# A change to a kernel

A Trainium2 kernel in raw Bass. Each change is traced through the code before it is run; then its result is given, and at the end why.

## The inputs

From the reference program:

~~~python
D_MODEL = 2048
BATCH = 1
SEQ = 256
DEPTH = 1
ATT_HEAD_DIM = 128
ATT_HEADS_PER_GROUP = 8
DILATION_GROUPS = ((128, 1), (512, 4), (2048, 16))
N_ATT_GROUPS = len(DILATION_GROUPS)
ATT_GROUP_WIDTH = ATT_HEADS_PER_GROUP * ATT_HEAD_DIM
ROPE_DIM = ATT_HEAD_DIM // 4
ROPE_THETA = 500000.0
ATT_BLOCK = 128
RET_HEADS = 8
RET_QK_DIM = D_MODEL // 16
RET_V_DIM = 2 * RET_QK_DIM
RET_CHUNK = 128
RET_ROT_BASE = 10000.0
N_EXPERT_GROUPS = 4
EXPERTS_PER_GROUP = 8
N_EXPERTS = N_EXPERT_GROUPS * EXPERTS_PER_GROUP
TOP_K = 2
EXPERT_HIDDEN = D_MODEL // 4
MOE_BLOCK = 128
ALPHA = (2.0 * DEPTH) ** 0.25
BETA = (8.0 * DEPTH) ** -0.25
LN_EPS = 1e-5
NEG_INF = -1e30
IN_SPLITS = (N_ATT_GROUPS * ATT_GROUP_WIDTH,) * 3 + (RET_HEADS * RET_QK_DIM,) * 2 + (RET_HEADS * RET_V_DIM,) * 2 + (D_MODEL,) * 2
IN_WIDTH = sum(IN_SPLITS)
kernel_name = "hybrid_dilated_attn_retention_hmoe_deepnorm"
_drawn_inputs = setup_inputs
def setup_inputs(seed: int = 0) -> dict:
    key = jax.random.key(seed)
    ks = jax.random.split(key, 17)
    f32 = jnp.float32
    L, D = DEPTH, D_MODEL
    nrm = lambda k, shape, scale: jax.random.normal(k, shape, f32) * scale
    return {
        "x": nrm(ks[0], (BATCH, SEQ, D), 1.0),
        "positions": jnp.broadcast_to(jnp.arange(SEQ, dtype=jnp.int32), (BATCH, SEQ)),
        "w_in": nrm(ks[1], (L, D, IN_WIDTH), D ** -0.5),
        "w_branch_attn": nrm(ks[2], (L, ATT_GROUP_WIDTH, D), ATT_GROUP_WIDTH ** -0.5),
        "w_branch_ret": nrm(ks[3], (L, RET_HEADS * RET_V_DIM, D), (RET_HEADS * RET_V_DIM) ** -0.5),
        "w_out": nrm(ks[4], (L, D, D), BETA * D ** -0.5),
        "ln1_scale": 1.0 + nrm(ks[5], (L, D), 0.02),
        "ln1_bias": nrm(ks[6], (L, D), 0.02),
        "w_group_router": nrm(ks[7], (L, D, N_EXPERT_GROUPS), D ** -0.5),
        "b_group_router": nrm(ks[8], (L, N_EXPERT_GROUPS), 0.01),
        "w_expert_router": nrm(ks[9], (L, N_EXPERT_GROUPS, D, EXPERTS_PER_GROUP), D ** -0.5),
        "b_expert_router": nrm(ks[10], (L, N_EXPERT_GROUPS, EXPERTS_PER_GROUP), 0.01),
        "w_expert_gate": nrm(ks[11], (L, N_EXPERTS, D, EXPERT_HIDDEN), D ** -0.5),
        "w_expert_up": nrm(ks[12], (L, N_EXPERTS, D, EXPERT_HIDDEN), D ** -0.5),
        "w_expert_down": nrm(ks[13], (L, N_EXPERTS, EXPERT_HIDDEN, D), BETA * EXPERT_HIDDEN ** -0.5),
        "ln2_scale": 1.0 + nrm(ks[14], (L, D), 0.02),
        "ln2_bias": nrm(ks[15], (L, D), 0.02),
    }
def setup_inputs(seed=0):
    import zlib
    import numpy as np
    out = dict(_drawn_inputs(seed))
    spreads = {}
    factors = {'b_group_router': 18.636, 'b_expert_router': 8.0, 'ln2_scale': 7.768, 'ln2_bias': 7.664}
    for name, (base, spread) in spreads.items():
        noise = np.random.default_rng([zlib.crc32(name.encode()), seed]).standard_normal(out[name].shape)
        drawn = base * np.exp(spread * noise) if base else spread * noise
        out[name] = __import__('jax').numpy.asarray(drawn.astype(out[name].dtype))
    for name, factor in factors.items():
        out[name] = (out[name] * factor).astype(out[name].dtype)
    return out
~~~

## The kernel

This version passes the check below. Parts that the changes do not touch are left out, as marked.

~~~python
import math
from contextlib import ExitStack
import numpy as np
import concourse.bass as bass
from concourse import mybir
F32 = mybir.dt.float32
F32R = mybir.dt.float32r
I32 = mybir.dt.int32
U32 = mybir.dt.uint32
ALU = mybir.AluOpType
ACT = mybir.ActivationFunctionType
AX_X = mybir.AxisListType.X
P = 128
SEQ = 256
TOK = SEQ // P
D = 2048
KD = D // P
CH = 512
# ... lines 19 to 28 left out
NE, NGRP, EPG = 32, 4, 8
HID = 512
# ... lines 31 to 69 left out
ATT_AT = [65, 86, 98, 110]
RET_AT = [121 + 6 * h for h in range(HH)]
EARLY_ROTS = [c for c in ROTS if CHUNKS[c][0] in ("qa", "ka")]
TURNS = sorted([(READ[c] + 3 + (0 if c in EARLY_ROTS else 3 * t), "chunk", c, t) for c in ROTS for t in range(TOK)]
               + [(ATT_AT[h] + 13, "head", h, 0) for h in range(HH)])
NT = len(TURNS)
BR_TILES = (AW + RW) // P // KT
BR = 4 * BR_TILES
OUT = 4 * TPC
T2 = 2 * TILES
T3 = T2 + BR
T4 = T3 + OUT
NA = AW // P // KT
def branch_tile(n):
    j, i = divmod(n, BR_TILES)
    if j < 3:
        return (j, True, i) if i < NA else (j, False, i - NA)
    return (j, False, i) if i < BR_TILES - NA else (j, True, i - BR_TILES + NA)
A_END = [BR_TILES * j + NA - 1 for j in range(3)] + [BR - 1]
R_END_AT = [BR_TILES * (j + 1) - 1 for j in range(3)] + [BR - 1 - NA]
M_PAIRS = {-1: 0, 0: 1, 1: 2, 2: 3, 3: 4, 4: 5, 7: 6, 8: 7}
M_READ = {6: 0, 7: 1}
def out_pair(j):
    return 2 * ((j + 1) % 2)
def ret_bank(j):
    return 6 if j == 3 else 2
KQ = 8
UNITS = 6
GU = 4
KB2 = KH // (UNITS - GU)
QS = KD // KQ
X_BANKS = 6
X_AFTER = ((0,), (1,), (2, 3), (4, 5), (6, 7))
ANGLES_AT, TRIG_AT, TABLES_AT = (4, 5, 6), 7, 8
PAIRS = 4
def place(kind, e):
    return 3 * e + (-1, 0, 4)[kind]
ORDER = sorted((place(kind, e), kind, e) for e in range(2 * PAIRS) for kind in range(3))
def loads_until(kind, k, parts):
    at = place(kind, k)
    return sum(1 for p, kd, _ in ORDER if p <= at and p % PAIRS == at % PAIRS and kd in parts)
LAST_PLACES = {(2, NE - 3): 3, (2, NE - 2): 0, (0, NE - 1): 1, (1, NE - 1): 2, (2, NE - 1): 3}
LAST_PAIR = LAST_PLACES[2, NE - 1]
MORE_PAIRS = (1, 2, 3)
ALL_LOADS = [[sum(1 for e in range(NE) for kind in range(3)
                  if LAST_PLACES.get((kind, e), place(kind, e) % PAIRS) == q
                  and (c == 0 or kind < 2 or e >= NE - 3)) for c in range(2)] for q in range(PAIRS)]
EARLY = {14: (2, 0, 0), 30: (0, 0, 0)}
ROUTER_AT = (3, 4, 5, 6, 7, 8, 9)
WR_LOADS = 1 + NGRP + 2 * 2 + 2
Z_TURN = {11: 0, 18: 1, 26: 2}
Z_COPY = {n + 2: j for n, j in Z_TURN.items()}
# ... lines 122 to 127 stand in the diff
C_INV = C_ID + P
NI = ROT_A + ROT_R
C_FIRST = C_INV + NI
C_TRI = C_FIRST
C_QS = C_TRI + P
C_KS = C_QS + 2 * TOK * HH
C_MASK = C_KS + 2 * TOK * HH
C_END = C_MASK + KEYS
R_IOTA = 0
R_U = R_IOTA + ASSIGN
R_ONE = R_U + P
R_E = R_ONE + P
R_P = R_E + NE
R_ROW = R_P + 1
R_ID = R_ROW + 1
R_END = R_ID + P
def constants():
    t = np.arange(P)
    first = np.zeros((P, C_END), np.float32)
    col = C_MASK
    for tile in range(TOK):
        q = tile * P + t[:, None]
        k = np.arange((tile + 1) * P)[None, :]
        for window, dilation in GROUPS:
            ok = (k <= q) & (q - k <= window) & ((q - k) % dilation == 0)
            first[:, col:col + k.size] = np.where(ok, 0.0, NEG)
            col += k.size
    first[:, C_ID:C_ID + P] = np.eye(P)
    first[:, C_TRI:C_TRI + P] = t[:, None] <= t[None, :]
    inv_a = 500000.0 ** (-np.arange(0, 2 * ROT_A, 2) / (2 * ROT_A))
    inv_r = 10000.0 ** (-np.linspace(0.0, 1.0, ROT_R))
    first[:, C_INV:C_INV + NI] = np.concatenate([inv_a, inv_r])
    gamma = 1.0 - 2.0 ** (-5.0 - np.arange(HEADS))
    n = (np.arange(TOK)[None, :] * P + t[:, None]).astype(np.float64)
    for half in range(2):
        for tile in range(TOK):
            for h in range(HH):
                at = (half * TOK + tile) * HH + h
                g = gamma[half * HH + h]
                first[:, C_QS + at] = g ** n[:, tile]
                first[:, C_KS + at] = g ** -n[:, tile] * DH ** -0.5
    route = np.zeros((P, R_END), np.float32)
    route[:, R_IOTA:R_IOTA + ASSIGN] = np.arange(ASSIGN)
    route[:, R_U:R_U + P] = t[:, None] < t[None, :]
    route[:, R_ONE:R_ONE + P] = 1.0
    route[:, R_E:R_E + NE] = np.arange(NE)
    route[:, R_P] = t
    route[:, R_ROW] = t % ROWS
    route[:, R_ID:R_ID + P] = np.eye(P)
    return first, route
def build(nc, x, positions, w_in, w_branch_attn, w_branch_ret, w_out, ln1_scale, ln1_bias,
          w_group_router, b_group_router, w_expert_router, b_expert_router, w_expert_gate,
# ... lines 180 to 244 left out
    ZACC = at("ZACC", 0, [TOK, D])
    WT0 = [at(f"WT0_{c}", kb, [8 * CH]) for c, kb in enumerate((0, 24))]
    RC = at("RC", 196, [R_END])
# ... lines 248 to 323 left out
    GS = at("GS", 31, [SEQ], F32R)
# ... lines 325 to 331 left out
    WROW = at("WROW", 200.4, [1])
# ... lines 333 to 336 left out
    LN2_AT = slice(ROWS, ROWS + QD)
    GS29 = at("GS29", 196.25, [SEQ], F32R)
    GS30 = at("GS30", 197.25, [SEQ], F32R)
    W29 = at("W29", 200.44, [1])
# ... lines 341 to 400 left out
    y_act, y_dve, g_ready, spread, added = (sem("y_act"), sem("y_dve"), sem("g_ready"),
                                            sem("spread"), sem("added"))
# ... lines 403 to 407 left out
    half_weight, slots_ready, slots_summed, idx_ready = (
        sem("half_weight"), sem("slots_ready"), sem("slots_summed"), sem("idx_ready"))
# ... lines 410 to 462 left out
    GU_BANK, HT_BANK, Y_BANK, XE_BANK, SPREAD = 0, 1, 2, 3, 4
# ... lines 464 to 473 left out
    def _(sp):
        def load_x(q):
            if q == 0:
                for part, done in ((0, x_first), (1, x_landed[0])):
                    cols = slice(part * SEQ, (part + 1) * SEQ)
                    sp.dma_start(XN[:, :, cols], x_rows[:, :, cols]).then_inc(done, 16)
# ... lines 480 to 552 left out
        for n in range(OUT):
# ... lines 554 to 561 left out
            if n == 11:
                sp.wait_ge(m_turned, 8)
                sp.dma_start(RC[:], route_consts).then_inc(rc_landed, 16)
# ... lines 565 to 569 left out
        def load_apart(c, j0, j1):
            cols = slice(j0 * HID, j1 * HID)
            sp.dma_start(WT0[c][:, cols], (gate_w, up_w)[c][:, 0, 1, cols]).then_inc(t_landed[c], 16)
# ... lines 573 to 590 left out
        for part in range(4):
            if part < 3:
                sp.wait_ge(gu_part, part + 1)
            else:
                sp.wait_ge(gu_used, GU + 2)
            at_p = slice(2 * part * HID, (2 * part + 2) * HID)
            if part < 3:
                sp.dma_start(W[q][:, 0, at_p], gate_w[:, 1, 1, (2 * part + 2) * HID:(2 * part + 4) * HID]).then_inc(
                    (part_landed, part_landed, w_landed[q][0])[part], 16)
            sp.dma_start(W[q][:, 1, at_p], up_w[:, 1, 1, at_p]).then_inc(
                w_landed[q][1] if part == 3 else part_landed, 16)
# ... lines 602 to 635 left out
        for part in range(2):
            for c in range(2):
                cols = slice(part * 4 * HID, (part + 1) * 4 * HID)
                sp.dma_start(W[q][:, c, cols], (gate_w, up_w)[c][:, NE - 1, 1, cols]).then_inc(
                    (w_landed[q][c], late_landed[c])[part], 16)
# ... lines 641 to 645 left out
        def store_rows(run):
            for n in range(2):
                cols = slice(n * 2 * CH, (n + 1) * 2 * CH)
                sp.wait_ge(normed, 4 * run + 2 * n + 2)
                sp.dma_start(out_rows[:, :, cols], OB[:, :, cols]).then_inc(stored, 16)
# ... lines 651 to 669 left out
    def _(pe):
# ... lines 671 to 673 left out
        def keep_busy(bank, count, left, right):
            for _ in range(count):
                pe.matmul(PS[:, bank], left, right, start=True, stop=True)
        pe.wait_ge(warm_ready, 1)
        keep_busy(0, 3, SM[:, 0:P], SM[:, P:P + CH])
# ... lines 679 to 693 left out
        keep_busy(0, 1, SM[:, 0:P], SM[:, P:P + CH])
# ... lines 695 to 830 left out
        rid = RC[:, R_ID:R_ID + P]
        NR = NGRP + NE
        def turn_z(j, t):
            for b in range(4):
                mm = pe.transpose(PS[:, (7 if b < 2 else 3) if j == 3 and t else 6 + t, b * P:(b + 1) * P],
                                  Z[:, t, j * CH:(j + 1) * CH].rearrange("p (c b) -> p b c", b=4)[:, b], rid)
# ... lines 837 to 850 left out
        for n in range(OUT):
# ... lines 852 to 880 left out
            if n == CC_AT:
                pe.wait_ge(zt_read, TOK)
                pe.matmul(PS[:, 6, 0:2 * NR], RC[:, R_ONE:R_ONE + P], RCC[:].rearrange("p m n -> p (m n)"),
# ... lines 884 to 886 left out
        upper, ones = RC[:, R_U:R_U + P], RC[:, R_ONE:R_ONE + P]
# ... lines 888 to 892 left out
        keep_busy(2, FILL, rid, RC[:, R_IOTA:R_IOTA + CH])
# ... lines 894 to 905 left out
            pe.matmul(PS[:, 7, PNS:PNS + NE], ones, AC[:, 1], start=False, stop=True).then_inc(counted, 1)
        def gather(item):
            pe.wait_ge(sel_ready, item * TOK + TOK)
            if isinstance(item, int) and item < 2:
                pe.wait_ge(z_norm, TOK)
            else:
                pe.wait_ge(xe_stored, item * QS)
            sel, bank = (SEL1 if isinstance(item, int) and item == 1 else SEL), xe_bank(item)
            for t in range(TOK):
                channels = ZN[:, t].rearrange("p (j c h k) -> p j h c k", j=QS, h=QD // QS, k=KQ * QS // QD)
                for m in range(QD):
                    mm = pe.matmul(PS[m * ROWS:(m + 1) * ROWS, bank].rearrange("p (c k) -> p c k", c=P),
                                   sel[:, t], channels[:, m // 2, m % 2], start=t == 0, stop=t == TOK - 1)
            mm.then_inc(gathered, 1)
        def turn_rows(item):
            pe.wait_ge(xg_stored, item + 1)
            for k in range(KD // QD):
                mm = pe.transpose(PS[:, xe_bank(item), k * P:(k + 1) * P],
                                  xg(item)[:].rearrange("p (c k) -> p k c", c=P)[:, k], rid)
            mm.then_inc(xe_turned, 1)
        def gate_up(item, k4, q, rows, more=False, gathered_between=None, last=False):
            by_place = isinstance(item, int) and item < 2 and q == 0
            if not by_place:
                pe.wait_ge(xe_stored, item * QS + (q + 1))
            pair_q = MORE_PAIRS[q] if more else LAST_PLACES[q, item] if last else place(q, k4) % PAIRS
            apart = isinstance(item, int) and item == 0 and q == 1
            if isinstance(item, int) and item == 1 and q == 1:
                pe.wait_ge(part_landed, 16 * 6)
            for m in range(2):
                if apart:
                    pe.wait_ge(t_landed[m], 16 * 3)
                elif more:
                    pe.wait_ge(w_landed[pair_q][m], item * 16 + 16 * (ALL_LOADS[pair_q][m] + 1 - NE))
                elif last:
                    pe.wait_ge(w_landed[pair_q][m], 16 * ALL_LOADS[pair_q][m])
                elif m == 0:
                    pe.wait_ge(w_landed[pair_q][0], item * 12 + (16 * loads_until(q, k4, (0, 1, 2)) - 12 * k4))
                else:
                    pe.wait_ge(w_landed[pair_q][1], item * 8 + (16 * loads_until(q, k4, (0, 1)) - 8 * k4))
            for j in range(KQ):
                k = KQ * q + j
                odd = j % 2
                if by_place and j < KQ - 1:
                    pe.wait_ge(xe_first, item * (KQ - 1) + j + 1)
                elif by_place:
                    pe.wait_ge(xe_stored, item * QS + 1)
                for m in range(2):
                    c0 = (2 * odd + m) * ROWS
                    w, at_j = WT0[m] if apart else W[pair_q][:, m], j
                    if isinstance(item, int) and item == 1 and q == 1 and m == 0:
                        w, at_j = (W11, j) if j < 2 else (w, j - 2)
# ... lines 957 to 962 stand in the diff
                    mm.then_inc(gu_part, 1)
                    if j == 3:
                        gather(gathered_between)
                    elif j == 5:
                        turn_rows(gathered_between)
            mm.then_inc(gu_used, 2)
        def turn_hidden(item):
            if isinstance(item, int):
                pe.wait_ge(h_ready, item + 1)
            for b in range(KH):
                mm = pe.transpose(PS[:, HT_BANK, b * ROWS:(b + 1) * ROWS],
                                  HB[0:ROWS].rearrange("p (c b) -> p b c", b=KH)[:, b],
                                  RC[0:ROWS, R_ID:R_ID + ROWS])
            mm.then_inc(h_turned, 1)
        def turn_hidden_more(item):
            pe.wait_ge(h_ready, item + 1)
            for b in range(KH):
                mm = pe.matmul(PS[:, HT_BANK, b * ROWS:(b + 1) * ROWS],
                               HB[0:ROWS].rearrange("p (c b) -> p b c", b=KH)[:, b],
                               RC[0:ROWS, R_ID:R_ID + ROWS], start=True, stop=True)
            mm.then_inc(h_turned, 1)
        def down(item, k4, blocks, first=False, halves=False, more=False):
            pair_q = MORE_PAIRS[2] if more else LAST_PLACES[2, item] if halves else place(2, k4) % PAIRS
            for b in blocks:
                if b == 0:
                    pe.wait_ge(ht_ready, item + 1)
                    if not first:
                        pe.wait_ge(y_dve, item)
                if halves:
                    if b % KB2 == 0:
                        pe.wait_ge(w_landed[pair_q][b // KB2],
                                   16 * (ALL_LOADS[pair_q][b // KB2] - (1 if pair_q == LAST_PAIR else 0)))
                elif b == 0 and more:
                    pe.wait_ge(w_landed[pair_q][0], item * 16 + 16 * (ALL_LOADS[pair_q][0] + 1 - NE))
                elif b == 0:
                    pe.wait_ge(w_landed[pair_q][0], item * 12 + (16 * loads_until(2, k4, (0, 1, 2)) - 12 * k4))
                if first and b == KB2:
                    pe.wait_ge(w_landed[pair_q][1], 16)
                for m in range(QD):
                    col = (b % KB2) * D + m * QC
                    mm = pe.matmul(PS[m * ROWS:(m + 1) * ROWS, Y_BANK], HT[:, b],
                                   W[pair_q][:, b // KB2, col:col + QC], start=b == 0, stop=b == KH - 1)
                if b % KB2 == KB2 - 1:
                    mm.then_inc(d_used, 1)
        def down_last():
            item = NE - 1
            pe.wait_ge(ht_ready, item + 1)
            for b in range(KH):
                u = b // KB2
                if b == 0:
                    pe.wait_ge(w_landed[LAST_PAIR][0], 16 * ALL_LOADS[LAST_PAIR][0])
                elif b == KB2:
                    pe.wait_ge(w_landed[LAST_PAIR][1], 16 * ALL_LOADS[LAST_PAIR][1])
                elif b == KH - 1:
                    pe.wait_ge(last_landed, 16)
                for m in range(QD):
                    col = (b % KB2) * D + m * QC
                    mm = pe.matmul(PS[m * ROWS:(m + 1) * ROWS, XE_BANK], HT[:, b],
                                   W[LAST_PAIR][:, u, col:col + QC], start=False, stop=b == KH - 1)
            mm.then_inc(last_summed, 1)
        def down_again():
            pe.wait_ge(again, 1)
            for b in range(KH):
                for m in range(QD):
                    col = (b % KB2) * D + m * QC
                    mm = pe.matmul(PS[m * ROWS:(m + 1) * ROWS, Y_BANK], HT[:, b],
                                   W[LAST_PAIR][:, b // KB2, col:col + QC], start=b == 0, stop=b == KH - 1)
                if b % KB2 == KB2 - 1:
                    mm.then_inc(d_used, 1)
        def gather_sums():
            pe.wait_ge(xe_stored, NE * QS)
            pe.wait_ge(added, (NE - 1) * 4 + 2)
            for t in range(TOK):
                for m in range(QD):
                    pe.matmul(PS[m * ROWS:(m + 1) * ROWS, XE_BANK], SEL[:, t],
                              ZACC[:, t, m * QC:(m + 1) * QC], start=t == 0, stop=False)
        def number_slots():
            pe.wait_ge(slots_ready, 1)
            for m in range(QD):
                for t in range(TOK):
                    mm = pe.matmul(PS[m * ROWS:(m + 1) * ROWS, Y_BANK, 0:1], SEL[:, t], TOKV[:, t:t + 1],
                                   start=t == 0, stop=t == TOK - 1)
            mm.then_inc(slots_summed, 1)
        def join_stats():
# ... lines 1047 to 1061 stand in the diff
                    if part == 1 and m % 2:
                        mm.then_inc(spread, 1)
        def take(item):
            return XE[:, item % 2]
        def spread_norm(j):
            if j == 1:
                pe.wait_ge(table_ready, 1)
            if j < 2:
                pe.wait_ge(s1_landed, 32)
            else:
                pe.wait_ge(based, j - 1)
            for v in range(2):
                for r in range(QD):
                    row = v * KD + j * QD + r
                    mm = pe.matmul(PS[:, norm_bank(j) + v, r * P:(r + 1) * P],
                                   RC[0:2 * KD, R_ID + row:R_ID + row + 1].broadcast_to((2 * KD, P)), LN1R[0:2 * KD],
                                   start=True, stop=True)
            mm.then_inc(s1_spread, 1)
# ... lines 1080 to 1086 stand in the diff
                pe.matmul(PS[:, norm_bank(j) + v], ROW1[LN2_AT, j], LN2H[LN2_AT, v], start=True, stop=False,
                          tile_position=(ROWS, 0))
                mm = pe.matmul(PS[:, norm_bank(j) + v], ROW1[LN2_AT, j], LN2L[LN2_AT, v], start=False, stop=True,
                               tile_position=(ROWS, 0))
            mm.then_inc(s2_spread, 1)
        def spread_compact():
            pe.wait_ge(normed, 3)
            each = ROW1[LN2_AT].rearrange("p j c -> p (j c)")[:, 0:QD * P:QD]
            for v in range(2):
                pe.matmul(PS[:, SPREAD + v], each, LN2H[LN2_AT, v], start=True, stop=False,
                          tile_position=(ROWS, 0))
                mm = pe.matmul(PS[:, SPREAD + v], each, LN2L[LN2_AT, v], start=False, stop=True,
                               tile_position=(ROWS, 0))
            mm.then_inc(s2_spread, 1)
        gather(0)
        place_rows()
        turn_rows(0)
        count_rows()
        pe.wait_ge(sel_ready, 2 * TOK)
        gate_up(0, 0, 0, take(0), gathered_between=1)
        gate_up(1, 1, 0, take(1))
        gate_up(0, 0, 1, take(0))
        gather(2)
        gate_up(1, 1, 1, take(1))
        turn_hidden(0)
        pe.wait_ge(diag_ready, 1)
        for f in range(2):
            pe.matmul(PS[:, 6 + f], ones, DIAG[:, f].rearrange("p a n -> p (a n)"), start=True,
                      stop=True).then_inc(row_sums, 1)
        turn_rows(2)
        down(0, 0, range(KH), first=True)
        pe.wait_ge(h_ready, 2)
        gate_up(2, 2, 0, take(0))
        turn_hidden(1)
        gather(3)
        gate_up(2, 2, 1, take(0))
        turn_rows(3)
        down(1, 1, range(KH))
        spread_norm(0)
        pe.wait_ge(val_ready, 1)
        pe.wait_ge(row_read, 2)
        pe.matmul(PS[0:1, 6, 0:MORE], VAL[:, 0:1], rid[:, 0:MORE], start=True, stop=True)
        pe.matmul(PS[0:1, 6, MORE:MORE + 1], VAL[:, 1:2], rid[:, 0:1], start=True,
                  stop=True).then_inc(row_done, 1)
        for j in range(1, 4):
            spread_norm(j)
        for t in range(TOK):
            spread_rows(0, t)
        pe.wait_ge(h_ready, 3)
        gate_up(3, 3, 0, take(1))
        turn_hidden(2)
        def ahead(i, k):
            k1, k2, k3 = (k + 1) % PAIRS, (k + 2) % PAIRS, (k + 3) % PAIRS
            spread_rows(i, 0)
            gather(i + 3)
            gate_up(i + 2, k2, 1, take(k % 2))
            turn_rows(i + 3)
            down(i + 1, k1, range(KH))
            spread_rows(i, 1)
            if not isinstance(i, int):
                pe.wait_ge(h_ready, i + 3)
                gate_up(i + 3, k3, 0, take((k + 1) % 2))
                turn_hidden(i + 2)
        with pe.Fori(0, NE // PAIRS - 2) as four:
            for k in range(PAIRS):
                ahead(four * PAIRS + (k + 1), (k + 1) % PAIRS)
        for i in range(NE - 7, NE - 4):
            ahead(i, i % PAIRS)
            pe.wait_ge(h_ready, i + 3)
            gate_up(i + 3, (i + 3) % PAIRS, 0, take((i + 1) % 2))
            turn_hidden(i + 2)
        spread_rows(NE - 4, 0)
        gather(NE - 1)
        gate_up(NE - 2, 2, 1, take(0))
        turn_rows(NE - 1)
        down(NE - 3, 1, (0, 1), halves=True)
        spread_rows(NE - 4, 1)
# ... lines 1164 to 1184 stand in the diff
        n_more = pe.value_load(ITAB[0:1, MORE:MORE + 1], min_val=0, max_val=MORE)
        with pe.If(n_more > 0):
            pe.wait_ge(joined, 1)
            pe.wait_ge(last_done, 1)
            down_again()
            for t in range(TOK):
                spread_rows(NE - 1, t)
            with pe.Fori(0, MORE) as i:
                with pe.If(i < n_more):
                    pe.wait_ge(y_dve, i + NE)
                    gather(i + NE)
                    turn_rows(i + NE)
                    for q in range(QS):
                        gate_up(i + NE, 0, q, take(0), more=True)
                    turn_hidden_more(i + NE)
                    down(i + NE, 0, range(KH), more=True)
                    for t in range(TOK):
                        spread_rows(i + NE, t)
            pe.wait_ge(z_more, 1)
            for j in range(4):
                spread_norm2(j, 1)
    @block.scalar
    def _(act):
        act.sem_inc(tile_used, RING)
        act.sem_inc(sums_read, 1)
        act.sem_inc(turn_read, 1)
        def high_x(b):
            act.wait_ge(x_turned, b + 1)
            act.activation(XH[:, 2 * b:2 * b + 2].rearrange("p k n -> p (k n)"), PS[:, 2 + b % X_BANKS],
                           ACT.Copy).then_inc(x_high, 1)
        def read_chunk(half, c):
            kind, g, _, _ = CHUNKS[c]
            act.wait_ge(tile_used, half * TILES + TPC * (c + 1) + RING)
            src = PS[:, pair(half, c):pair(half, c) + 2]
            if c in NATS:
                before = [d for d in NATS if d < c]
                if before and before[-1] in ROTS:
                    act.wait_ge(turned, half * NT + turn_index("chunk", before[-1], 1) + 1)
                elif before:
                    act.wait_ge(g_used, half * len(GRS) + GRS.index(before[-1]) + 1)
                if kind == "gr":
                    act.activation(TH[:], src, ACT.Tanh, scale=0.5)
                if kind in ("qr", "kr"):
                    c0 = (C_QS if kind == "qr" else C_KS) + half * TOK * HH
                    for t in range(TOK):
                        for h in range(HH):
                            at_s = c0 + t * HH + h
                            last = act.activation(NAT[:, t, h * DH:(h + 1) * DH], PS[:, pair(half, c) + t, h * DH:(h + 1) * DH],
                                                  ACT.Copy, scale=CST[:, at_s:at_s + 1])
                    last.then_inc(nat_ready, 1)
                else:
                    act.activation(NAT[:], src, ACT.Copy).then_inc(nat_ready, 1)
# ... lines 1237 to 1378 left out
        def y_high(item, w=WROW):
# ... lines 1380 to 1383 left out
            act.activation(YH[:], PS[:, Y_BANK], ACT.Copy, scale=w[:, 0:1]).then_inc(y_act, 1)
# ... lines 1385 to 1408 left out
        y_high(NE - 3, W29)
# ... lines 1410 to 1431 left out
    def _(dve):
        dve.memset(SM[:, 0:P + CH], 1.0).then_inc(warm_ready, 1)
        def angles(part):
            if part == 0:
# ... lines 1436 to 1448 left out
            if part == 1:
# ... lines 1450 to 1456 left out
            if part == 2:
# ... lines 1458 to 1602 left out
        def router_weights(m):
# ... lines 1604 to 1608 left out
            elif m <= 4:
                ks = slice(4 * (m - 1), 4 * m)
# ... lines 1611 to 1640 left out
        for n in range(OUT):
# ... lines 1642 to 1645 left out
            if n == CC_AT + LAG:
# ... lines 1647 to 1649 left out
                dve.tensor_scalar(REV[:], RC[:, R_E:R_E + NE], -1.0, float(NE), ALU.mult, ALU.add)
# ... lines 1651 to 1682 left out
        def row(c0, n):
            return RC[:, c0:c0 + n][:, None, :].broadcast_to((P, TOK, n))
# ... lines 1685 to 1724 left out
        for t in range(TOK):
            dve.scalar_tensor_tensor(SEL[:, t], RC[:, R_IOTA:R_IOTA + ROWS], PS[:, 6, 2 * t:2 * t + 1],
                                     AC[:, t, 0:1].broadcast_to((P, ROWS)), ALU.is_equal,
                                     ALU.mult).then_inc(sel_ready, 1)
        for t in range(TOK):
            dve.scalar_tensor_tensor(SEL1[:, t], RC[:, R_IOTA:R_IOTA + ROWS], PS[:, 6, 2 * t + 1:2 * t + 2],
# ... lines 1731 to 1740 left out
        def select(at):
            for t in range(TOK):
                dve.tensor_scalar(SELF[:, t], RC[:, R_IOTA:R_IOTA + ROWS], at[:, 0, t:t + 1], None, ALU.is_equal)
            dve.drain()
            for t in range(TOK):
                dve.scalar_tensor_tensor(SEL[:, t], RC[:, R_IOTA:R_IOTA + ROWS], at[:, 1, t:t + 1],
# ... lines 1747 to 1775 left out
        dve.tensor_tensor(OVER[:], NS[:, :, None].broadcast_to((P, NE, steps)),
                          RC[:, R_IOTA + ROWS:R_IOTA + SEQ:ROWS][:, None, :].broadcast_to((P, NE, steps)), ALU.is_gt)
# ... lines 1778 to 1785 left out
        dve.tensor_tensor(PA[:], PA[:], RC[:, R_E:R_E + NE], ALU.subtract)
# ... lines 1787 to 1807 left out
        ident = RC[:, R_ID:R_ID + P]
# ... lines 1809 to 1813 left out
        pidx = RC[:, R_P:R_P + 1]
# ... lines 1815 to 1819 left out
        dve.tensor_tensor(PB[:], PA[:], RC[:, R_E:R_E + NE], ALU.mult)
# ... lines 1821 to 1824 left out
        def hidden(item):
            dve.wait_ge(odd_copied, item + 1)
            dve.tensor_tensor(GSUM_H[0:ROWS], PS[0:ROWS, gu_bank(item)], GB[0:ROWS], ALU.add)
            dve.tensor_tensor(USUM_H[0:ROWS], PS[ROWS:2 * ROWS, gu_bank(item)], UB[0:ROWS],
                              ALU.add).then_inc(h_summed, 1)
            dve.wait_ge(tanh_done, item + 1)
            dve.scalar_tensor_tensor(SG[0:ROWS], TG[0:ROWS], 1.0, GSUM_H[0:ROWS], ALU.add, ALU.mult)
            dve.drain()
            dve.scalar_tensor_tensor(HB[0:ROWS], SG[0:ROWS], 0.5, USUM_H[0:ROWS], ALU.mult,
                                     ALU.mult).then_inc(h_ready, 1)
        def hidden_last():
            item = NE - 1
            dve.wait_ge(gate_copied, 1)
            dve.tensor_tensor(GSUM_H[0:ROWS], PS[0:ROWS, gu_bank(item)], GB[0:ROWS],
                              ALU.add).then_inc(tanh_ready, 1)
            dve.wait_ge(odd_copied, item + 1)
            dve.tensor_tensor(USUM_H[0:ROWS], PS[ROWS:2 * ROWS, gu_bank(item)], UB[0:ROWS],
                              ALU.add).then_inc(h_summed, 1)
            dve.wait_ge(tanh_done, item + 1)
            dve.scalar_tensor_tensor(SG[0:ROWS], TG[0:ROWS], 1.0, GSUM_H[0:ROWS], ALU.add, ALU.mult)
            dve.drain()
            dve.scalar_tensor_tensor(HB[0:ROWS], SG[0:ROWS], WHALF[0:ROWS, 0:1], USUM_H[0:ROWS], ALU.mult,
                                     ALU.mult).then_inc(h_ready, 1)
        def row_weights(item, wrow=WROW):
            dve.drain()
            dve.tensor_scalar(PBASE[:], PBASE[:], float(ROWS), None, ALU.add)
            dve.drain()
            dve.tensor_scalar(HIT[:].rearrange("p n t -> p (n t)"), YPR[:], PBASE[:, 0:1], None, ALU.is_equal)
            dve.drain()
            dve.tensor_tensor(HITW[:].rearrange("p n t -> p (n t)"), HIT[:].rearrange("p n t -> p (n t)"),
                              WTR[:], ALU.mult)
            dve.drain()
            dve.tensor_reduce(wrow[:], HITW[:].rearrange("p n t -> p (n t)"), AX_X, ALU.add).then_inc(w_ready, 1)
        def row_tokens(item, gs=GS):
            dve.drain()
            dve.tensor_tensor(gs[:], HIT[:, 0], HIT[:, 1], ALU.add).then_inc(g_ready, 1)
        def y_low(item, w=WROW):
            dve.wait_ge(y_act, item + 1)
            dve.scalar_tensor_tensor(YL[:], PS[:, Y_BANK], w[:, 0:1], YH[:].bitcast(F32),
                                     ALU.mult, ALU.subtract).then_inc(y_dve, 1)
        def add_rows(item, t):
            for n in range(2):
                dve.wait_ge(spread, item * 4 + (2 * t + n + 1))
                z = ZACC[:, t, n * 2 * QC:(n + 1) * 2 * QC].rearrange("p (m c) -> p m c", m=2)
                dve.tensor_tensor(z, PS[:, SPREAD + 2 * n:SPREAD + 2 * n + 2], z, ALU.add).then_inc(added, 1)
        def row_stats():
            dve.drain()
            for t in range(TOK):
                for j in range(4):
                    dve.bn_stats(BS2[:, t, j], ZACC[:, t, j * CH:(j + 1) * CH])
            dve.drain()
            for t in range(TOK):
# ... lines 1877 to 1894 stand in the diff
            for t in range(TOK):
                dve.scalar_tensor_tensor(ZACC[:, t, cols], ZN[:, t, cols], ALPHA, PS[:, norm_bank(j)], ALU.mult, ALU.mult)
            dve.drain()
            for t in range(TOK):
                last = dve.scalar_tensor_tensor(ZACC[:, t, cols], PS[:, norm_bank(j) + 1], ALPHA, ZACC[:, t, cols],
                                                ALU.mult, ALU.add)
            last.then_inc(based, 1)
        hidden(0)
        select_next(3)
        hidden(1)
        for f, rows in enumerate((YPR, WTR)):
            dve.wait_ge(row_sums, f + 1)
            dve.tensor_copy(rows[:], PS[:, 6 + f]).then_inc(row_read, 1)
        dve.tensor_scalar(PBASE[:], RC[:, R_ROW:R_ROW + 1], float(-ROWS), None, ALU.add)
        row_weights(0)
        row_tokens(0)
        y_low(0)
        select_next(4)
        hidden(2)
        dve.wait_ge(row_done, 1)
        dve.tensor_copy(ITAB[0:1, 0:MORE + 1], PS[0:1, 6, 0:MORE + 1]).then_inc(table_ready, 1)
        for j in range(4):
            norm_base(j)
        dve.drain()
        dve.sem_inc(added, 2)
        for t in range(TOK):
            add_rows(0, t)
        row_weights(1)
        row_tokens(1)
        with dve.Fori(1, NE - 4) as i:
            y_low(i)
            add_rows(i, 0)
            select_next(i + 4)
            hidden(i + 2)
            row_weights(i + 1)
            add_rows(i, 1)
            row_tokens(i + 1)
        row_weights(NE - 3, W29)
# ... lines 1933 to 1948 stand in the diff
                                     float(QD * (t * P - SEQ * QD)), ALU.mult, ALU.add)
        last.then_inc(slots_ready, 1)
        dve.tensor_tensor(SLOT[:], RC[:, R_P:R_P + 1], RC[:, R_ROW:R_ROW + 1], ALU.subtract)
        for m in range(QD):
            dve.tensor_scalar(JOIN[:, m * ROWS:(m + 1) * ROWS], RC[:, R_IOTA:R_IOTA + ROWS], RC[:, R_ROW:R_ROW + 1],
                              None, ALU.is_equal)
        dve.drain()
        for m in range(QD):
# ... lines 1957 to 1975 stand in the diff
        dve.drain()
        dve.tensor_tensor(BSX[:], BS3[:, None, :].broadcast_to((P, QD, 6)), OWN[:], ALU.mult).then_inc(part_stats, 1)
        dve.wait_ge(joined, 1)
        dve.bn_aggr(MV3[:], PS[:, Y_BANK, 8:8 + 6 * QD])
        dve.drain()
        dve.tensor_scalar(VE3[:], MV3[:, 1:2], LN_EPS, None, ALU.add).then_inc(last_var, 1)
        dve.wait_ge(lnc_ready, 1)
        dve.scalar_tensor_tensor(LZ[:], PS[:, XE_BANK], MV3[:, 0:1], LNC[:, 0], ALU.subtract, ALU.mult)
        dve.wait_ge(last_rstd, 1)
        dve.drain()
        dve.scalar_tensor_tensor(LZ[:], LZ[:], RSTD3[:, 0:1], LNC[:, 1], ALU.mult, ALU.add).then_inc(last_done, 1)
        with dve.If(n_more > 0):
            row_tokens(NE - 1)
            dve.memset(WROW[:], 1.0)
            dve.drain()
            dve.sem_inc(again, 1)
            y_low(NE - 1)
            for t in range(TOK):
                add_rows(NE - 1, t)
            with dve.Fori(0, MORE) as i:
                with dve.If(i < n_more):
                    select_next(i + NE)
                    hidden(i + NE)
                    row_weights(i + NE)
                    row_tokens(i + NE)
                    y_low(i + NE)
                    for t in range(TOK):
                        add_rows(i + NE, t)
            dve.drain()
            dve.sem_inc(z_more, 1)
            row_stats()
            dve.wait_ge(stored, 16 * TOK)
            for j in range(4):
                norm_rows(j, 1)
    @block.gpsimd
    def _(pool):
        pool.memset(EPS[:], LN_EPS)
        pool.drain()
        def rstd(var, tmp, dst, half_neg, wait, value, done):
            pool.wait_ge(wait, value)
            pool.tensor_tensor(tmp, var, EPS[:, 0:tmp.shape[1]], ALU.add)
            pool.drain()
            pool.tensor_tensor(dst, tmp, half_neg, ALU.pow).then_inc(done, 1)
        for half in range(2):
            for h in range(HH):
                rstd(MV[:, :, 1], VE[:], RSTD[:], HALFN[:], r_stats, half * HH + h + 1, r_rstd)
        pool.wait_ge(ln_stats, 1)
        pool.tensor_tensor(RSTD1[:], VE1[:], NHF[:], ALU.pow).then_inc(ln_rstd, 1)
        pool.wait_ge(table_ready, 1)
        n_more = pool.value_load(ITAB[0:1, MORE:MORE + 1], min_val=0, max_val=MORE)
        rstd(MV2[:, :, 1], VE2[:], RSTD2[:], NHF[:], d_stats, 1, c_rstd)
        pool.wait_ge(last_var, 1)
        pool.tensor_tensor(RSTD3[:], VE3[:], NHF[:, 0:1], ALU.pow).then_inc(last_rstd, 1)
        pool.wait_ge(idx_ready, 1)
# ... lines 2030 to 2055 left out
~~~

## The check

Each version is built for the chip and then run in the instruction-level simulator with its race detector on. The run must end, and the outputs must be finite and agree with the reference within bounds. A version can fail by a data race, a semaphore race, a deadlock, NaN or inf, wrong values, a read of memory that it has not written, or a refusal by the build. The simulator fills memory that was never written with NaN and refuses most reads of bytes that still belong to an earlier tile.

## Change 1, to the kernel above

~~~diff
--- before.py
+++ after.py
@@ -122,6 +122,7 @@
 Z_LOGIT = {n + 4: j for n, j in Z_TURN.items()}
 CC_AT = 16
 FILL = 5
+LAST_FILL = 2
 LATE = {12: (0, 0, 1), 15: (2, 0, 1), 18: (0, 1, 0), 21: (0, 1, 1)}
 KEYS = NG * P + NG * SEQ
 C_ID = 0
@@ -957,6 +958,7 @@
                     mm = pe.matmul(PS[c0:c0 + ROWS, gu_bank(item)], rows[:, k, 0:ROWS],
                                    w[:, at_j * HID:(at_j + 1) * HID], start=k < 2, stop=k >= KD - 2)
                 if last and q == 1 and j == 3:
+                    spread_norm2(2)
                     for m in range(2):
                         pe.wait_ge(late_landed[m], 16)
                 if gathered_between is not None and j % 2 and j < KQ - 1:
@@ -1047,15 +1049,18 @@
             pe.wait_ge(part_stats, 1)
             pe.matmul(PS[:, Y_BANK, 8:8 + 6 * QD], JOIN[:], BSX[:].rearrange("p j s -> p (j s)"),
                       start=True, stop=True).then_inc(joined, 1)
-        def spread_rows(item, t, gs=GS):
+        def spread_rows(item, t, gs=GS, by_pairs=False):
             if t == 0:
                 pe.wait_ge(g_ready, item + 1)
                 pe.wait_ge(y_act, item + 1)
-            pe.wait_ge(added, item * 4 + 2 * t + 2)
+            if not by_pairs:
+                pe.wait_ge(added, item * 4 + 2 * t + 2)
             for part, y in ((0, YH), (1, YL)):
                 if t == 0 and part == 1:
                     pe.wait_ge(y_dve, item + 1)
                 for m in range(QD):
+                    if by_pairs and part == 0 and m % 2 == 0:
+                        pe.wait_ge(added, item * 4 + 2 * t + 1 + m // 2)
                     rows = slice(m * ROWS, (m + 1) * ROWS)
                     mm = pe.matmul(PS[:, SPREAD + m], gs[rows, t * P:(t + 1) * P], y[rows, :],
                                    start=part == 0, stop=part == 1)
@@ -1080,7 +1085,8 @@
         def spread_norm2(j, run=0):
             if j == 0:
                 pe.wait_ge(ln2_low, 1)
-                pe.wait_ge(added, ((NE - 1) * 4 + 2) if run == 0 else (NE * 4 + 2))
+            if j < 2:
+                pe.wait_ge(added, (NE - 1 + run) * 4 + 1 + j)
             if j >= 2:
                 pe.wait_ge(normed, 4 * run + j - 1)
             for v in range(2):
@@ -1164,21 +1170,22 @@
         down(NE - 3, 1, (2, 3), halves=True)
         pe.wait_ge(h_ready, NE - 1)
         turn_hidden(NE - 2)
-        spread_rows(NE - 3, 0, GS29)
+        spread_rows(NE - 3, 0, GS29, by_pairs=True)
         down(NE - 2, 2, (0, 1), halves=True)
-        spread_rows(NE - 3, 1, GS29)
+        spread_rows(NE - 3, 1, GS29, by_pairs=True)
         down(NE - 2, 2, (2, 3), halves=True)
         for t in range(TOK):
-            spread_rows(NE - 2, t, GS30)
+            spread_rows(NE - 2, t, GS30, by_pairs=True)
         number_slots()
         spread_norm2(0)
         spread_norm2(1)
         gate_up(NE - 1, 3, 0, take(1), last=True)
         gather_sums()
-        spread_norm2(2)
         gate_up(NE - 1, 3, 1, take(1), last=True)
         spread_norm2(3)
         spread_compact()
+        pe.wait_ge(idx_ready, 1)
+        keep_busy(Y_BANK, LAST_FILL, rid, ZACC[:, 0, 0:CH])
         turn_hidden(NE - 1)
         down_last()
         join_stats()
@@ -1877,18 +1884,23 @@
                 last = dve.bn_aggr(MV2[:, t], BS2[:, t].rearrange("p j s -> p (j s)"))
             last.then_inc(d_stats, 1)
             dve.drain()
-        def norm_rows(j, run):
+        def centre_rows(j, run):
             cols = slice(j * CH, (j + 1) * CH)
             dve.wait_ge(s2_spread, 5 * run + j + 1)
             for t in range(TOK):
                 dve.scalar_tensor_tensor(OB[:, t, cols], ZACC[:, t, cols], MV2[:, t, 0:1], PS[:, norm_bank(j)],
                                          ALU.subtract, ALU.mult)
+        def scale_rows(j, run):
+            cols = slice(j * CH, (j + 1) * CH)
             dve.wait_ge(c_rstd, run + 1)
             dve.drain()
             for t in range(TOK):
                 last = dve.scalar_tensor_tensor(OB[:, t, cols], OB[:, t, cols], RSTD2[:, t:t + 1],
                                                 PS[:, norm_bank(j) + 1], ALU.mult, ALU.add)
             last.then_inc(normed, 1)
+        def norm_rows(j, run):
+            centre_rows(j, run)
+            scale_rows(j, run)
         def norm_base(j):
             dve.wait_ge(s1_spread, j + 1)
             cols = slice(j * CH, (j + 1) * CH)
@@ -1933,16 +1945,18 @@
         row_tokens(NE - 3, GS29)
         y_low(NE - 4)
         add_rows(NE - 4, 0)
-        hidden(NE - 2)
         row_weights(NE - 2, W30)
         row_tokens(NE - 2, GS30)
         for j in range(QD):
             dve.tensor_copy(ROW1[LN2_AT, j], RC[LN2_AT, R_ID + ROWS + j:R_ID + ROWS + j + 1].broadcast_to((QD, P)))
         dve.wait_ge(ln2_high, 1)
         dve.tensor_tensor(LN2L[LN2_AT], LN2[LN2_AT], LN2H[LN2_AT].bitcast(F32), ALU.subtract).then_inc(ln2_low, 1)
+        hidden(NE - 2)
         add_rows(NE - 4, 1)
         row_weights(NE - 1)
-        dve.drain()
+        y_low(NE - 3, W29)
+        for t in range(TOK):
+            add_rows(NE - 3, t)
         dve.tensor_scalar(WHALF[:], WROW[:], 0.5, None, ALU.mult)
         for t in range(TOK):
             last = dve.tensor_scalar(TOKV[:, t:t + 1], RC[:, R_P:R_P + 1], float(QD),
@@ -1957,19 +1971,18 @@
             dve.tensor_scalar(OWN[:, m], SLOT[:].broadcast_to((P, 6)), float(m * ROWS), None, ALU.is_equal)
         dve.drain()
         dve.tensor_scalar(SLOT[:], SLOT[:], 1.0 / ROWS, float(QD * SEQ * QD), ALU.mult, ALU.add)
-        y_low(NE - 3, W29)
-        for t in range(TOK):
-            add_rows(NE - 3, t)
         y_low(NE - 2, W30)
         for t in range(TOK):
             add_rows(NE - 2, t)
         row_stats()
-        for j in range(3):
-            norm_rows(j, 0)
-        hidden_last()
-        norm_rows(3, 0)
         dve.wait_ge(slots_summed, 1)
         dve.tensor_tensor(IDX[:], PS[:, Y_BANK, 0:1], SLOT[:], ALU.add).then_inc(idx_ready, 1)
+        for j in range(2):
+            norm_rows(j, 0)
+        centre_rows(2, 0)
+        hidden_last()
+        scale_rows(2, 0)
+        norm_rows(3, 0)
         n_more = dve.value_load(ITAB[0:1, MORE:MORE + 1], min_val=0, max_val=MORE)
         dve.wait_ge(last_summed, 1)
         dve.bn_stats(BS3[:], PS[:, XE_BANK])
~~~

### Trace

1. The hunks in order.
- H1: new constant `LAST_FILL = 2`.
- H2: `spread_norm2(2)` moves inside `gate_up(NE-1, 3, 1, last=True)` at j == 3; banks `norm_bank(2)`, +1; waits `normed`.
- H3: `spread_rows(by_pairs)` splits the `added` wait per bank pair; banks 4..7.
- H4: `spread_norm2` waits `added` separately for j = 0 and 1.
- H5: PE tail uses `by_pairs` for items 29 and 30, drops the old `spread_norm2(2)`, and adds a wait on `idx_ready` and `keep_busy` into `Y_BANK` reading `ZACC[:, 0, 0:CH]`.
- H6: `norm_rows` splits into `centre_rows` and `scale_rows`.
- H7: `hidden(30)` moves later, a `dve.drain()` is removed, `y_low(29)` and `add_rows(29)` move before the WHALF, TOKV, SLOT, JOIN and OWN writes.
- H8: the IDX write moves before the norms; `hidden_last` sits between `centre_rows(2)` and `scale_rows(2)`.

2. Counting `added`. `dve.sem_inc(added, 2)` comes first, then two increments per `add_rows`. After `add_rows(item, t)` part n the value is 2 + 4·item + 2t + n + 1. Part n reads banks `SPREAD + 2n` and `SPREAD + 2n + 1`.

3. H3. Does a spread matmul overwrite a pair the previous add still reads?
- Item 29, t=0: m=0 waits 117. `add_rows(28,1)` gives 117 at n=0 (banks 4, 5) and 118 at n=1 (banks 6, 7). m=2 waits 118.
- Item 29, t=1: waits 119 and 120, from `add_rows(29,0)`.
- Item 30, t=0: waits 121 and 122, from `add_rows(29,1)`. t=1: 123 and 124, from `add_rows(30,0)`.
- In every case m=0,1 write banks 4, 5 after their reader is done while DVE may read 6, 7, which are different banks.
- Each m has its own bank, so `start=part == 0` clears nothing of another group.

4. Can an `added` wait be met by a different increment? All increments come from DVE instructions on one queue. Value 119 needs `spread >= 117`, which needs the PE matmuls that follow the wait at 118, so the count cannot run ahead of these waits.

5. H4. Run 0: j=0 waits 125 and j=1 waits 126, from `add_rows(30,1)` n=0 and n=1. Run 1: 129 and 130, from `add_rows(31,1)`. The body of `norm_bank` is left out. The printed waits (`normed` ≥ j−1, `based` ≥ j−1) describe two alternating pairs. The waits fit if even j takes 4, 5 and odd j takes 6, 7, which agrees with `spread_compact` writing `SPREAD + v` after `normed >= 3`. In run 1 with `n_more > 0`, `pe.wait_ge(z_more, 1)` precedes both calls and follows a drain, so the smaller values add no exposure there.

6. H2, possible deadlock. PE, mid `gate_up(31, q=1)`, waits `normed >= 1`. DVE reaches `norm_rows(0,0)` after `row_stats`, the `slots_summed` wait and `s2_spread >= 1`. `number_slots` and `spread_norm2(0)` both precede `gate_up(31, 3, 0)` on PE. `c_rstd` comes from POOL after `d_stats`. None of these depends on the unfinished gate_up.

7. H2, PSUM bits. The interleaved matmuls use `start=True` in `norm_bank(2)`. The open gate/up group sits in `gu_bank(31)`, whose body is left out. The Trainium skill, "PSUM — Partial Sum Buffer", says a first matmul clears the bits only in its own bank. The constants give `GU_BANK = 0` and `SPREAD = 4`, so the groups are apart on the printed numbers. The order of `s2_spread` increments stays 0, 1, 2, 3, compact.

8. H8, DVE tail against PE.
- `centre_rows(2)` needs `s2_spread >= 3`, given inside gate_up.
- `hidden_last` needs the finished gate_up through ACT; PE finishes it with `normed >= 1` only.
- `spread_norm2(3)` waits `normed >= 2`, given before `centre_rows(2)`.
- `spread_compact` waits `normed >= 3`, given by `scale_rows(2)`. That follows `hidden_last`, which needs nothing after `spread_compact`.
- `turn_hidden(31)` waits `h_ready`, already raised. No cycle appears.
- `scale_rows(2)` keeps its `dve.drain()` before reading OB, and banks of j=2 stay untouched until `normed >= 3`.

9. The IDX move. It reads `PS[:, Y_BANK, 0:1]` after `slots_summed`. SLOT was last written before `y_low(30)`, and `row_stats` drains in between. POOL waits `last_var` before `idx_ready`, so its order is unchanged.

10. `keep_busy(Y_BANK, ...)`. It writes all 512 columns of bank 2.
- Earlier readers are `y_high(30)`, `y_low(30)` and the IDX add. `idx_ready` is attached to the IDX instruction. `y_low(30)` incremented `y_dve`, which `spread_rows(30,0)` waited on, as it did `y_act`.
- The later user `join_stats` writes columns 8.. with `start=True` and overwrites them. DVE reads only those columns, after `joined`.
- `down_again` also starts its groups afresh.
- Operands: `rid` [128,128] and `ZACC[:, 0, 0:512]`, the same moving tensor that `gather_sums` feeds to a matmul, and `rid` is a matmul operand in `keep_busy(2, FILL, rid, ...)`. The output is 512 columns, one bank.
- ZACC's last write is `add_rows(30,1)`, covered by `gather_sums` waiting `added >= 126`. The next write is in the `n_more` branch, behind `spread`, which PE raises later.
- The values are finite sums and are discarded.

11. H7, the removed drain. `row_weights(31)` ends in `tensor_reduce(WROW)`, and WHALF reads WROW. The Trainium skill, "VectorE: DVE Perf Modes", warns that a same-engine read after write needs a semaphore or an intervening op. Now `y_low(29)` and four adds lie between. The reduce increments `w_ready`, but DVE does not wait on it directly. An indirect chain through `w_ready` exists if `y_high(29)` waits on `w_ready` at that value; its wait lines are left out. W29 was the 30th `row_weights` call, so the needed value would be 30, while the WROW reduce is the 32nd. Through `w_ready` the printed lines therefore show no wait from the reduce to the WHALF read, and there is no drain between them.

12. Testing step 11 further. `add_rows(29,0)` waits `spread >= 117`. That follows PE's wait on `y_dve >= 30`, raised on completion of `y_low(29)`, which is issued after the reduce. The skill page on PSUM states that the VectorE queue is strict FIFO. The completion of a later DVE instruction, observed through PE and back, thus stands between the reduce and the WHALF read, and five DVE ops intervene. This closes the doubt raised in step 11.

13. H7, other neighbours.
- `row_weights(30)` opens with a drain after `add_rows(28,0)`.
- `hidden(30)` touches GSUM_H, SG and HB only. PE waits `h_ready >= 31` after `spread_rows(28,1)` and `down(29)`. `hidden(30)` precedes `add_rows(28,1)` and needs `ln2_high` first; the ACT line raising that is left out. A cycle would need it placed behind work that waits for `hidden(30)` or a later DVE instruction.
- `slots_ready` now follows `add_rows(29,1)`. `number_slots` comes after `spread_rows(30,1)` on PE, so the value is already there.
- `add_rows(29,t)` to `add_rows(30,t)` on ZACC: drains lie between.
- `y_low(29)` writes YL after `y_act >= 30`, and after `add_rows(28,1)` saw the spreads that read it.

14. Weighing. The semaphore counts match by hand and no printed wait forms a cycle. The residual risks, in order: the WHALF read of WROW without a drain, closed by `dve.wait_ge(spread, ...)` in `add_rows(29,0)` through `y_dve`; the unseen position of `ln2_high`; the unseen `norm_bank`. The filler write to `Y_BANK` is closed by `pe.wait_ge(idx_ready, 1)`. The forecast is a pass.

Verdict before the run: it passes the check (chance of passing: 72 in 100).

### Result

The version passed the check. It also gave the right result on a Trainium2 chip.

## Why change 1 passed

A near version read memory that it had not written, or went out of bounds:

~~~text
RuntimeError: Attempt to read data for sbuf tensor RC_112 (id: 70) accessed memory that's potentially conflicting with
  - GS29_196 (line 185, 
~~~

From that version to this one:

~~~diff
--- before.py
+++ after.py
@@ -1186,5 +1186,5 @@
         spread_compact()
         pe.wait_ge(idx_ready, 1)
-        keep_busy(Y_BANK, LAST_FILL, rid, RC[:, R_IOTA:R_IOTA + CH])
+        keep_busy(Y_BANK, LAST_FILL, rid, ZACC[:, 0, 0:CH])
         turn_hidden(NE - 1)
         down_last()
~~~

The fragile place is the moving operand of the new filler, `keep_busy(Y_BANK, LAST_FILL, rid, ZACC[:, 0, 0:CH])`. The deciding rule is the check's, and the message shows it at work: most reads of bytes held by another tensor are refused, the near version's among them, even when the product is discarded.

`RC` sits at 196, `GS29` at 196.25. Taking these as KiB and the elements as 4 bytes (the body of `at` is left out), `GS29` covers RC columns 64 to 319 and `GS30` columns 320 to 575. The near version read `RC[:, R_IOTA:R_IOTA + CH]`, columns 0 to 511, after `row_tokens(NE - 3, GS29)` had written there. The message names that pair, RC_112 and `GS29`; a clash with `GS30` is likely too.

The same slice stands in the passing kernel, in `keep_busy(2, FILL, rid, RC[:, R_IOTA:R_IOTA + CH])`. That call runs before `gather(0)`, long before `GS29` is written.

`ZACC` holds its own bytes: `norm_base` and `add_rows` write it, and `gather_sums` has already waited for `added` ≥ 126, the last add before the `n_more` branch. `pe.wait_ge(idx_ready, 1)` keeps the filler out of `Y_BANK` until `IDX` has read it. No run of the near version on a chip is shown.

The trace in hindsight. Step 10 decided it: it found the last writer of `ZACC`, the wait at 126 and `idx_ready`. It cleared `rid` only by its earlier use and never compared RC's placement with `GS29` and `GS30`, the overlap that failed the near version.

Step 13 is false in "touches GSUM_H, SG and HB only": `hidden` also writes `USUM_H` and reads `GB`, `UB`, `TG` and `gu_bank(item)`. The counts 117 to 130 recompute correctly.

Steps 5 and 7 rested on the left-out `norm_bank` and `gu_bank`, step 11 on `y_high`'s waits, step 13 on `ln2_high`. The pass settles these for the check, and the `WROW` read without a drain as well.

To carry over. When a filler matmul or any late read is added to a kernel with hand-placed SBUF tensors, convert the operand's columns to byte offsets and compare them with every tensor placed over the same range. A slice that was valid early may belong to another name by then, and the check refuses most such reads even if the result is thrown away.
